# Step schedule of the convolution chunks across the projection loop

A Trainium2 kernel in Tile, reviewed for correctness before it was run.

## The reference

~~~python
import math
import jax, jax.numpy as jnp
from jax import lax
import numpy as np
D_MODEL = 1024
BATCH = 1
SEQ = 2048
DEPTH = 1
GRID_W = 64
CTX_LEN = 256
MIX_DIM = D_MODEL
ATT_DIM = MIX_DIM // 2
CONV_DIM = MIX_DIM - ATT_DIM
HEAD_DIM = 64
N_HEADS = ATT_DIM // HEAD_DIM
NA_ROWS = 8
NA_COLS = 16
CONV_WIDTH = 31
D_FF = 4 * D_MODEL
IN_PROJ_DIM = 3 * ATT_DIM + 2 * CONV_DIM
N_MOD = 6
ROPE_BASE = 10000.0
EPS = 1e-6
kernel_name = 'hymba_na_conformer_dit_block'
def rms_norm(x, g):
    xf = x.astype(jnp.float32)
    y = xf * lax.rsqrt(jnp.mean(xf * xf, axis=-1, keepdims=True) + EPS)
    return (y * g.astype(jnp.float32)).astype(x.dtype)
def modulate(h, shift, scale):
    return h * (1 + scale) + shift
def split_heads(t):
    b, l, _ = t.shape
    return t.reshape(b, l, N_HEADS, HEAD_DIM)
def split_proj(p):
    q = split_heads(p[..., :ATT_DIM])
    k = split_heads(p[..., ATT_DIM:2 * ATT_DIM])
    v = split_heads(p[..., 2 * ATT_DIM:3 * ATT_DIM])
    u = p[..., 3 * ATT_DIM:]
    return q, k, v, u
def rope_half(xh, pos):
    n_pairs = xh.shape[-1] // 2
    inv_freq = ROPE_BASE ** (-jnp.arange(n_pairs, dtype=jnp.float32) / n_pairs)
    ang = pos.astype(jnp.float32)[:, None] * inv_freq[None, :]
    cos = jnp.cos(ang)[None, :, None, :]
    sin = jnp.sin(ang)[None, :, None, :]
    x1 = xh[..., :n_pairs].astype(jnp.float32)
    x2 = xh[..., n_pairs:].astype(jnp.float32)
    return jnp.concatenate([x1 * cos - x2 * sin, x2 * cos + x1 * sin], axis=-1).astype(xh.dtype)
def axial_rope(x, row_pos, col_pos):
    half = HEAD_DIM // 2
    return jnp.concatenate([rope_half(x[..., :half], row_pos),
                            rope_half(x[..., half:], col_pos)], axis=-1)
def conformer_conv(u, kernel, bias, ln_g, ln_b):
    a, b = jnp.split(u, 2, axis=-1)
    h = a * jax.nn.sigmoid(b)
    pad = CONV_WIDTH // 2
    h = lax.conv_general_dilated(h, kernel[:, None, :].astype(h.dtype), window_strides=(1,),
                                 padding=[(pad, pad)], dimension_numbers=('NWC', 'WIO', 'NWC'),
                                 feature_group_count=CONV_DIM) + bias
    hf = h.astype(jnp.float32)
    mu = jnp.mean(hf, axis=-1, keepdims=True)
    var = jnp.mean(jnp.square(hf - mu), axis=-1, keepdims=True)
    hn = (hf - mu) * lax.rsqrt(var + EPS) * ln_g + ln_b
    return jax.nn.silu(hn).astype(u.dtype)
def sq_relu_mlp(h, w1, w2):
    return jnp.square(jax.nn.relu(h @ w1)) @ w2
def context_attention(q, k, v):
    b, lc = q.shape[0], q.shape[1]
    s = jnp.einsum('bqhd,bkhd->bhqk', q, k).astype(jnp.float32) * HEAD_DIM ** -0.5
    p = jax.nn.softmax(s, axis=-1).astype(v.dtype)
    o = jnp.einsum('bhqk,bkhd->bqhd', p, v)
    return o.reshape(b, lc, ATT_DIM)
def neighbourhood_attention(q_rot, q, k_rot, v, k_ctx, v_ctx, rpb):
    b, l, h, dh = q.shape
    rows = l // GRID_W
    kr = min(NA_ROWS, rows)
    scale = dh ** -0.5
    q_rot_g = q_rot.reshape(b, rows, GRID_W, h, dh).transpose(1, 0, 2, 3, 4)
    q_g = q.reshape(b, rows, GRID_W, h, dh).transpose(1, 0, 2, 3, 4)
    k_g = k_rot.reshape(b, rows, GRID_W, h, dh)
    v_g = v.reshape(b, rows, GRID_W, h, dh)
    row_start = np.clip(np.arange(rows) - kr // 2, 0, rows - kr).astype(np.int32)
    col_start = np.clip(np.arange(GRID_W) - NA_COLS // 2, 0, GRID_W - NA_COLS)
    col_idx = (col_start[:, None] + np.arange(NA_COLS)[None, :]).astype(np.int32)
    col_off = (col_idx - np.arange(GRID_W)[:, None] + (NA_COLS - 1)).astype(np.int32)
    rpb_cols = rpb[:, :, col_off]
    def one_row(args):
        qr_rot, qr, r, rs = args
        k_rows = lax.dynamic_slice_in_dim(k_g, rs, kr, axis=1)
        v_rows = lax.dynamic_slice_in_dim(v_g, rs, kr, axis=1)
        kw = k_rows[:, :, col_idx]
        vw = v_rows[:, :, col_idx]
        row_off = rs + jnp.arange(kr) - r + (NA_ROWS - 1)
        bias = rpb_cols[:, row_off].transpose(0, 2, 1, 3)
        s_win = jnp.einsum('bqhd,biqjhd->bhqij', qr_rot, kw).astype(jnp.float32) * scale
        s_win = (s_win + bias.astype(jnp.float32)[None]).reshape(b, h, GRID_W, kr * NA_COLS)
        s_ctx = jnp.einsum('bqhd,bchd->bhqc', qr, k_ctx).astype(jnp.float32) * scale
        p = jax.nn.softmax(jnp.concatenate([s_win, s_ctx], axis=-1), axis=-1).astype(v.dtype)
        p_win = p[..., :kr * NA_COLS].reshape(b, h, GRID_W, kr, NA_COLS)
        p_ctx = p[..., kr * NA_COLS:]
        return (jnp.einsum('bhqij,biqjhd->bqhd', p_win, vw)
                + jnp.einsum('bhqc,bchd->bqhd', p_ctx, v_ctx))
    out = lax.map(one_row, (q_rot_g, q_g, jnp.arange(rows, dtype=jnp.int32), jnp.asarray(row_start)))
    return out.transpose(1, 0, 2, 3, 4).reshape(b, l, h * dh)
def setup_inputs(seed: int = 0) -> dict:
    key = jax.random.key(seed)
    ks = jax.random.split(key, 18)
    n = jax.random.normal
    return {
        'x': n(ks[0], (BATCH, SEQ, D_MODEL), jnp.float32),
        'c': n(ks[1], (BATCH, D_MODEL), jnp.float32),
        'ctx': n(ks[2], (BATCH, CTX_LEN, D_MODEL), jnp.float32),
        'c_ctx': n(ks[3], (D_MODEL,), jnp.float32),
        'w_ada': n(ks[4], (DEPTH, D_MODEL, N_MOD * D_MODEL), jnp.float32) * (0.5 * D_MODEL ** -0.5),
        'b_ada': 0.02 * n(ks[5], (DEPTH, N_MOD * D_MODEL), jnp.float32),
        'norm1_g': 1.0 + 0.02 * n(ks[6], (DEPTH, D_MODEL), jnp.float32),
        'norm2_g': 1.0 + 0.02 * n(ks[7], (DEPTH, D_MODEL), jnp.float32),
        'w_in': n(ks[8], (DEPTH, D_MODEL, IN_PROJ_DIM), jnp.float32) * D_MODEL ** -0.5,
        'dw_kernel': n(ks[9], (DEPTH, CONV_WIDTH, CONV_DIM), jnp.float32) * CONV_WIDTH ** -0.5,
        'dw_bias': 0.02 * n(ks[10], (DEPTH, CONV_DIM), jnp.float32),
        'conv_ln_g': 1.0 + 0.02 * n(ks[11], (DEPTH, CONV_DIM), jnp.float32),
        'conv_ln_b': 0.02 * n(ks[12], (DEPTH, CONV_DIM), jnp.float32),
        'rpb': 0.5 * n(ks[13], (DEPTH, N_HEADS, 2 * NA_ROWS - 1, 2 * NA_COLS - 1), jnp.float32),
        'w_out': n(ks[14], (DEPTH, MIX_DIM, D_MODEL), jnp.float32) * MIX_DIM ** -0.5,
        'w_mlp1': n(ks[15], (DEPTH, D_MODEL, D_FF), jnp.float32) * D_MODEL ** -0.5,
        'w_mlp2': n(ks[16], (DEPTH, D_FF, D_MODEL), jnp.float32) * D_FF ** -0.5,
        'final_g': 1.0 + 0.02 * n(ks[17], (D_MODEL,), jnp.float32),
    }
def reference(x, c, ctx, c_ctx, w_ada, b_ada, norm1_g, norm2_g, w_in, dw_kernel, dw_bias,
              conv_ln_g, conv_ln_b, rpb, w_out, w_mlp1, w_mlp2, final_g):
    l = x.shape[1]
    t = jnp.arange(l, dtype=jnp.int32)
    row_pos = t // GRID_W
    col_pos = t % GRID_W
    silu_c = jax.nn.silu(c)
    silu_cc = jax.nn.silu(c_ctx)[None]
    for i in range(DEPTH):
        last = i == DEPTH - 1
        mod_x = (silu_c @ w_ada[i] + b_ada[i])[:, None, :]
        mod_c = (silu_cc @ w_ada[i] + b_ada[i])[:, None, :]
        sh1, sc1, g1, sh2, sc2, g2 = jnp.split(mod_x, N_MOD, axis=-1)
        csh1, csc1, cg1, csh2, csc2, cg2 = jnp.split(mod_c, N_MOD, axis=-1)
        hx = modulate(rms_norm(x, norm1_g[i]), sh1, sc1)
        hc = modulate(rms_norm(ctx, norm1_g[i]), csh1, csc1)
        qx, kx, vx, ux = split_proj(hx @ w_in[i])
        if last:
            kvc = hc @ w_in[i][:, ATT_DIM:3 * ATT_DIM]
            kc, vc = split_heads(kvc[..., :ATT_DIM]), split_heads(kvc[..., ATT_DIM:])
        else:
            qc, kc, vc, uc = split_proj(hc @ w_in[i])
        qx_rot = axial_rope(qx, row_pos, col_pos)
        kx_rot = axial_rope(kx, row_pos, col_pos)
        attn_x = neighbourhood_attention(qx_rot, qx, kx_rot, vx, kc, vc, rpb[i])
        conv_x = conformer_conv(ux, dw_kernel[i], dw_bias[i], conv_ln_g[i], conv_ln_b[i])
        x_new = x + g1 * (jnp.concatenate([attn_x, conv_x], axis=-1) @ w_out[i])
        hx2 = modulate(rms_norm(x_new, norm2_g[i]), sh2, sc2)
        x_new = x_new + g2 * sq_relu_mlp(hx2, w_mlp1[i], w_mlp2[i])
        if not last:
            attn_c = context_attention(qc, kc, vc)
            conv_c = conformer_conv(uc, dw_kernel[i], dw_bias[i], conv_ln_g[i], conv_ln_b[i])
            ctx = ctx + cg1 * (jnp.concatenate([attn_c, conv_c], axis=-1) @ w_out[i])
            hc2 = modulate(rms_norm(ctx, norm2_g[i]), csh2, csc2)
            ctx = ctx + cg2 * sq_relu_mlp(hc2, w_mlp1[i], w_mlp2[i])
        x = x_new
    return rms_norm(x, final_g)
_drawn_inputs = setup_inputs
def setup_inputs(seed=0):
    import zlib
    import numpy as np
    out = dict(_drawn_inputs(seed))
    spreads = {}
    factors = {'ctx': 3.104,
     'norm1_g': 8.0,
     'norm2_g': 15.718,
     'dw_bias': 24.769,
     'conv_ln_g': 36.202,
     'conv_ln_b': 39.105,
     'rpb': 7.564,
     'final_g': 22.438}
    for name, (base, spread) in spreads.items():
        noise = np.random.default_rng([zlib.crc32(name.encode()), seed]).standard_normal(out[name].shape)
        drawn = base * np.exp(spread * noise) if base else spread * noise
        out[name] = __import__('jax').numpy.asarray(drawn.astype(out[name].dtype))
    for name, factor in factors.items():
        out[name] = (out[name] * factor).astype(out[name].dtype)
    return out
~~~

## The kernel before

This version produced NaN or inf:

~~~text
NonfiniteError: cv_d_71 has 45056 nan elements, 34.375%
~~~

Parts that the change does not touch are left out, as marked.

~~~python
from collections import deque
from contextlib import ExitStack
import numpy as np
import concourse.bass as bass
import concourse.tile as tile
from concourse import mybir
from concourse.masks import make_identity
from concourse._compat import with_exitstack
F32 = mybir.dt.float32
F32R = mybir.dt.float32r
BF16 = mybir.dt.bfloat16
AF = mybir.ActivationFunctionType
ALU = mybir.AluOpType
PSUM = bass.MemoryType.PSUM
DRAM = bass.MemoryType.DRAM
P = 128
D = 1024
S = 2048
CTX = 256
ROWS, W = 32, 64
HD = 64
FF = 4096
CW = 31
PAD = CW // 2
NKR, NKC = 8, 16
NEG = -1e30
EPS = 1e-6
KD = D // P
TB = 4
BLK = 1024
NB = S // BLK
CL = P - CW + 1
NCB = -(-S // CL)
HR = CL * (NCB - 1) + P
@with_exitstack
def hybrid_layer(ctx: ExitStack, tc: tile.TileContext, a: dict, out: bass.AP):
    nc = tc.nc
    TE, VE, SE, GE, SY = nc.tensor, nc.vector, nc.scalar, nc.gpsimd, nc.sync
    const = ctx.enter_context(tc.tile_pool(name="const", bufs=1))
    ring = ctx.enter_context(tc.tile_pool(name="ring", bufs=1))
    ps = ctx.enter_context(tc.tile_pool(name="ps", bufs=1, space=PSUM))
    dr = ctx.enter_context(tc.tile_pool(name="dr", bufs=1, space=DRAM))
    pall = ps.tile([P, 4096], F32, name="pall")
# ... lines 44 to 48 left out
    def raw(name, dt=F32):
        return ring.tile([P, 1024], dt, tag="R", bufs=4, name=name)
    def wtile(name):
        return ring.tile([P, 1024], F32R, tag="W", bufs=8, name=name)
    n_t = [0]
    def ttile(name, pool=None):
# ... lines 55 to 57 left out
        return pool.tile([P, 4096], F32R, tag="T", bufs=2, name=name)
    def gtile(shape, dt, name):
        return ring.tile(shape, dt, tag="G", bufs=4, name=name)
# ... lines 61 to 75 left out
    q_d = dr.tile([4, 2, 2, P, S], F32, name="q_d")
    k_d = dr.tile([4, P, S + CTX], F32, name="k_d")
    VW = ROWS * 40
    v_d = dr.tile([2 * VW + CTX, 2 * 512], F32, name="v_d")
    at_d = dr.tile([4, 2, P, S], F32, name="at_d")
    cv_d = dr.tile([4, P, S], F32, name="cv_d")
    h_d = dr.tile([HR, 512], F32, name="h_d")
    xn_d = dr.tile([S, D], F32, name="xn_d")
    xm_d = dr.tile([S - TB * P, D], F32, name="xm_d")
    xc_d = dr.tile([CTX, D], F32, name="xc_d")
    g_d = dr.tile([3, D], F32, name="g_d")
    rp_d = dr.tile([120, 96], F32, name="rp_d")
    ZL = 120 * 96 + 96
    z_d = dr.tile([32 * ZL + 16384], F32, name="z_d")
    tf_d = dr.tile([8, 2, 32, 15 * 40], F32, name="tf_d")
    ti_d = dr.tile([8, 2, 32, 14 * 40], F32, name="ti_d")
    bias_d = [dr.tile([16, 4, 32, n], F32, name=f"bias_d{i}") for i, n in enumerate((320, 440, 320))]
    ident = const.tile([P, P], F32, name="ident")
    ones = const.tile([P, P], F32, name="ones")
    epst = const.tile([P, 1], F32, name="epst")
    vcol = const.tile([P, 8], F32, name="vcol")
    sil = const.tile([P, 16], F32, name="sil")
    rst = const.tile([P, 16], F32, name="rst")
    tbp = ExitStack()
    tb_ = tbp.enter_context(tc.tile_pool(name="tb", bufs=1))
    ip = ExitStack()
    pa = ip.enter_context(tc.tile_pool(name="pa", bufs=1))
# ... lines 103 to 115 left out
    def x_tile(name):
        return pa.tile([P, D], F32, tag="x", bufs=4, name=name)
# ... lines 118 to 129 left out
    vrow = gtile([8, P], F32, "vrow")
    for i, nm in enumerate(("conv_ln_g", "conv_ln_b")):
        SY.dma_start(vrow[4 * i:4 * i + 4, :], kp(a[nm][0]))
    load_wada(1, 1)
    x0 = [x_tile(f"x0_{i}") for i in range(4)]
    gb = pa.tile([P, D], F32, tag="H", bufs=3, name="gb")
# ... lines 136 to 152 left out
    silh = pa.tile([P, KD, P], F32R, tag="cos", name="silh")
    sill = pa.tile([P, KD, P], F32R, tag="sin", name="sill")
# ... lines 155 to 172 left out
    def norm_mod(tiles, A, B, name, sq=None):
        n = len(tiles)
        ss = pa.tile([P, 4], F32, tag="ss", bufs=2, name=name + "ss")
        for i, xt in enumerate(tiles):
            jk = gtile([P, D], BF16, f"{name}j{i}")
            SE.activation(jk, xt, AF.Square, accum_out=ss[:, i:i + 1])
# ... lines 179 to 194 left out
    Ar = pa.tile([P, D], F32, name="Ar")
    Br = pa.tile([P, D], F32, name="Br")
    Ac = pa.tile([P, D], F32, tag="acc", bufs=2, name="Ac")
    Bc = pa.tile([P, D], F32, tag="acc", bufs=2, name="Bc")
    T0 = new_T("t00")
    ss0 = pa.tile([P, 4], F32, tag="ss", bufs=2, name="ss0")
# ... lines 201 to 221 left out
    def bias_start():
# ... lines 223 to 226 left out
        bt_["cm"] = pa.tile([64, 40], F32, name="cm")
# ... lines 228 to 306 left out
    BGP = -1000
    def pump(nv, npool):
        for i, (q, n) in enumerate(((bg, nv), (bgp, npool))):
            credit[i] = credit.get(i, 0) + n
            while q and credit[i] > 0:
# ... lines 312 to 318 left out
    def conv_loads():
        br = pa.tile([P, 512], F32, name="cbias")
# ... lines 321 to 331 left out
    def conv_tables():
        ab = pa.tile([P, 2, 512], F32, name="cab")
# ... lines 334 to 338 left out
        hl = pa.tile([P, 2, P + 2 * CL], F32R, name="chl")
# ... lines 340 to 344 left out
    class Conv:
# ... lines 346 to 348 left out
        def load(self):
            self.w = pa.tile([P, 2, 512], F32R, tag="H", bufs=3, name=f"cw{self.i}")
# ... lines 351 to 354 left out
        def fwd(self):
# ... lines 356 to 359 left out
            self.yh = pa.tile([P, 2, 512], F32R, tag="H", bufs=3, name=f"cyh{i}")
            self.yl = pa.tile([P, 2, 512], F32R, tag="H", bufs=3, name=f"cyl{i}")
            SE.copy(self.yh, y)
            VE.tensor_tensor(self.yl, y, f(self.yh), ALU.subtract)
        def inv(self):
# ... lines 365 to 368 left out
            self.o = pa.tile([CL, 512], F32, tag="acc", bufs=2, name=f"co{i}")
            st = pa.tile([CL, 10], F32, tag="cst", bufs=2, name=f"cst{i}")
# ... lines 371 to 375 left out
        def turn(self):
            i, o = self.i, cvc["ps"]
            cx = pa.tile([P, 4, CL], F32, tag="ccx", bufs=1, name=f"ccx{i}")
            for k in range(4):
                TE.transpose(o[:, k * CL:(k + 1) * CL], self.o[:, k * P:(k + 1) * P], ident[:CL, :CL])
            for k in range(4):
                SE.activation(cx[:, k, :], o[:, k * CL:(k + 1) * CL], AF.Silu, bias=lnb[:, k:k + 1],
                              scale=lng[:, k:k + 1])
            SY.dma_start(cv_d[:, :, self.t0:self.t0 + self.n].rearrange("k p n -> p k n"), cx[:, :, 0:self.n])
    cvs = [Conv(i) for i in range(NCB)]
    now = [0]
    def conv_at(d):
        i = ENTER.get(now[0] - d)
        if i is not None:
            (Conv.inv, Conv.turn)[d - 1](cvs[i])
    def conv_end():
        i = ENTER.get(now[0])
        if i is not None:
            cvs[i].split()
            cvs[i].fwd()
        i = ENTER.get(now[0] + 1)
        if i is not None:
            cvs[i].load()
    def ada_chunk(ch):
        box = {}
        def load(i):
            n, k = i // KD, i % KD
            r = pa.tile([P, 512], F32, tag="wr", bufs=2, name=f"wr{ch}_{i}")
            SY.dma_start(r, wada[k * P:(k + 1) * P, ch * D + n * 512:ch * D + (n + 1) * 512])
            box[i] = r
        def step(i):
            if i == 0:
                box["a"] = pa.tile([P, D], F32, tag="ada", bufs=1, name=f"ada{ch}")
                load(0)
                return
            if i < 2 * KD:
                load(i)
            r = box.pop(i - 1)
            n, k = (i - 1) // KD, (i - 1) % KD
            acc = box["a"][:, n * 512:(n + 1) * 512]
            if k == 0:
                VE.tensor_scalar(acc, r, sil[:, 0:1], None, ALU.mult)
            else:
                VE.scalar_tensor_tensor(acc, r, sil[:, k:k + 1], acc, ALU.mult, ALU.add)
            if i == 2 * KD:
                box["b"] = pa.tile([1, D], F32, tag="m1", bufs=2, name=f"br{ch}")
                SY.dma_start(box["b"], a["b_ada"][:, ch * D:(ch + 1) * D])
                pe_todo.append(finish)
        def finish():
            acc = box["a"]
            pg = psA(f"pg{ch}")
            for n in range(2):
                TE.matmul(pg[0:1, n * 512:(n + 1) * 512], ones[:, 0:1], acc[:, n * 512:(n + 1) * 512],
                          start=True, stop=True)
            br = box["b"]
            VE.tensor_tensor(br, pg[0:1, :], br, ALU.add)
            row = {2: 0, 4: 1, 3: 2}[ch]
            if ch == 4:
                gr = gtile([1, D], F32, "gr")
                SY.dma_start(gr, a["norm2_g"])
                VE.scalar_tensor_tensor(br, br, 1.0, gr, ALU.add, ALU.mult)
            SY.dma_start(g_d[row:row + 1, :], br)
        return [(0.6, lambda i=i: step(i)) for i in range(2 * KD + 1)]
    TH = [T0, None]
    def x_half(b, hf):
        tiles = []
        for i in range(4):
            if b == 0 and i < 2:
                xt = pa.tile([P, D], F32, tag="H", bufs=3, name=f"x{b}{hf}{i}")
            elif b == 0 and i == 2:
                xt = pa.tile([P, D], F32, tag="m1", bufs=2, name=f"x{b}{hf}{i}")
            elif b == 0:
                xt = pa.tile([P, D], F32, tag="ada", bufs=1, name=f"x{b}{hf}{i}")
            else:
                xt = x_tile(f"x{b}{hf}{i}")
            t0 = b * BLK + hf * 512 + i * P
            SY.dma_start(xt, xin[t0:t0 + P, :])
            tiles.append(xt)
        return tiles
    def norm_half(tiles, b, hf):
        scale, shift = norm_mod(tiles, Ar, Br, f"n{b}{hf}")
        for i in range(4):
            scale(i)
            shift(i, VE if b and hf and i % 2 else GE)
        return tiles
    def trans_half(tiles, b, hf, which=range(4)):
        if which[0] == 0:
            TH[hf] = new_T(f"t{b}{hf}")
        for i in which:
            sl = slice(i * P, (i + 1) * P)
            trans(tiles[i], TH[hf][0][:, :, sl], TH[hf][1][:, :, sl], f"tr{b}{hf}{i}")
    groups = []
    for b in range(NB):
        for ct in range(4):
            groups.append((b, "u", ct, [(1536 + ct * P, P), (2048 + ct * P, P)]))
        for sec in range(2):
            for gq in range(2):
                groups.append((b, "qk"[sec], gq, [(sec * 512 + gq * 256, 256)]))
        for gv in range(2):
            groups.append((b, "v", gv, [(1024 + gv * 256, 256)]))
    pend = {}
    tabs = {}
    cth = []
    def ctxT(k, sl):
        return cth[k // 4][:, k % 4, sl], cth[2 + k // 4][:, k % 4, sl]
    def rope_store(b, sec, gq, hf, pt):
        nm = f"{b}{sec}{gq}{hf}"
        cosT, sinT = tabs[b]
        tok = b * BLK + hf * 512
        ps2 = pt.rearrange("p (j n) -> p j n", j=2)
        sw = gtile([P, 2, 512], F32, "sw" + nm)
        m1 = pa.tile([P, 2, 512], F32, tag="m1", bufs=2, name="m1" + nm)
        cs = cosT[:, hf * 512:(hf + 1) * 512].unsqueeze(1).broadcast_to([P, 2, 512])
        sn = sinT[:, hf * 512:(hf + 1) * 512].unsqueeze(1).broadcast_to([P, 2, 512])
        VE.stream_shuffle(sw, ps2, [(i + 16) % 32 for i in range(32)])
        if sec == "k":
            VE.scalar_tensor_tensor(m1, ps2, HD ** -0.5, cs, ALU.mult, ALU.mult)
            VE.scalar_tensor_tensor(sw, sw, HD ** -0.5, sn, ALU.mult, ALU.mult)
            GE.tensor_tensor(m1, m1, sw, ALU.add)
            for j in range(2):
                SY.dma_start(k_d[gq * 2 + j][:, tok:tok + 512], m1[:, j, :])
            return
        VE.tensor_tensor(m1, ps2, cs, ALU.mult)
        for u, src in ((0, ps2), (1, m1)):
            if u == 1:
                GE.tensor_tensor(sw, sw, sn, ALU.mult)
                GE.tensor_tensor(m1, m1, sw, ALU.add)
            h = gtile([P, 2, 512], F32R, f"qh{nm}{u}")
            l = gtile([P, 2, 512], F32R, f"ql{nm}{u}")
            for j in range(2):
                for g in range(2):
                    sv = src[:, j, g * 256:(g + 1) * 256].rearrange("p (r h c) -> p h r c", r=4, h=2)
                    hv, lv = (t[:, j, g * 256:(g + 1) * 256].rearrange("p (h r c) -> p h r c", r=4, h=2) for t in (h, l))
                    SE.copy(hv, sv)
                    (VE if u == 0 else GE).tensor_tensor(lv, sv, f(hv), ALU.subtract)
            for hd in range(2):
                for z, t in ((0, h), (1, l)):
                    SY.dma_start(q_d[gq * 2:gq * 2 + 2, hd, u, z * 64:z * 64 + 64, tok:tok + 512].rearrange(
                        "j p n -> p j n"), f(t)[hd * 64:hd * 64 + 64])
    def v_tiles(gets, row, wget, gv, nm):
        pt = psA("pv" + nm)
        for i, get in enumerate(gets):
            for k in range(KD):
                lh, ll = get(k)
                rh, rl = wget(k, slice(0, 256))
                mm3(pt[:, i * 512:i * 512 + 256], lh, ll, rh, rl, k == 0, k == KD - 1)
        vt = gtile([P, 2, 4, 2, HD], F32R, "vt" + nm)
        for i in range(2):
            pr = pt[:, i * 512:i * 512 + 256].rearrange("p (h d) -> p h d", h=4)
            SE.copy(vt[:, i, :, 0, :], pr)
            VE.tensor_tensor(vt[:, i, :, 1, :], pr, f(vt)[:, i, :, 0, :], ALU.subtract)
        cols = slice(gv * 512, (gv + 1) * 512)
        vf = f(vt).rearrange("p i h s d -> p i (h s d)")
        if row is None:
            SY.dma_start(v_d[2 * VW:2 * VW + CTX, cols].rearrange("(i p) n -> p i n", p=P), vf)
            return
        def store():
            for w in range(2):
                for r in range(2):
                    dst = v_d[w * VW:(w + 1) * VW, cols].rearrange("(r c) n -> c r n", c=40)
                    SY.dma_start(dst[:, row + r:row + r + 3:2, :], vf[r * 64 + w * 24:r * 64 + w * 24 + 40])
        if gv == 1 and row >= ROWS - 8:
            v_last.append(store)
        else:
            store()
    square(2)
    square(3)
    rstd_of(ss0[:, 2:4], ss0[:, 2:4])
    wnext = load_win(groups[0][3], "w0")
    def in_order(start, engines):
        last = {}
        for i in nc.cur_bb.bb.instructions[start:]:
            if i.engine in last:
                tc.add_manual_dep(i, last[i.engine], mybir.DependencyInfo(
                    mybir.DependencyClass.NoSync, mybir.DependencyReason.DATA), reason="in_order")
            if i.engine in engines:
                last[i.engine] = i.name
    def first_x(i):
        trans(x0[i], T0[0][:, :, i * P:(i + 1) * P], T0[1][:, :, i * P:(i + 1) * P], f"tr0{i}")
    scale0(2)
    scale0(3)
    HV = [slice(0, 512), slice(512, 1024)]
    for h in HV:
        SE.copy(Br[0:64, h], pm[0][0:64, h])
        VE.tensor_copy(Br[64:128, h], pm[0][0:64, h])
        VE.tensor_tensor(x0[0][:, h], x0[0][:, h], Br[:, h], ALU.add)
    for o in (0, 64):
        SE.copy(Bc[o:o + 64, :], pm[0][64:128, :])
    VE.tensor_tensor(x0[1], x0[1], Br, ALU.add)
    first_x(0)
    first_x(1)
    for i in range(2, 4):
        VE.tensor_tensor(x0[i], x0[i], Br, ALU.add)
    row_A(Ac, 64, 64)
    free_ps.extend(pm_held)
    first_x(2)
    first_x(3)
    mix0 = Mix(0, lambda nm: gtile([P, 1024], F32, nm), None)
    NG = len(groups)
    G0 = NG // NB
    NS0 = 2 * G0
    ENTER = {n: i for i, n in enumerate([*range(12, 20), 22, 24, *range(27, 30), *range(31, 39)])}
    assert len(ENTER) == NCB
    BR0 = G0 + 4
    adas = {ch: ada_chunk(ch) for ch in (2, 3, 4)}
    ADA = {G0 - 1: 2, G0: 3, G0 + 2: 4}
    RATE = {"u": (5.2, 6), "q": (5.2, 4), "k": (5.2, 4), "v": (5.2, 6)}
    xt1 = xd = None
    wgets = {0: wnext}
    v_last = []
    def before(gi):
        nonlocal xt1, xd
        b, kind, idx, _ = groups[gi]
        wget = wgets[gi]
        if gi == 0:
            xt1 = norm_half(x_half(0, 1), 0, 1)
        if kind == "u" and idx == 0:
            cosT = pa.tile([P, BLK], F32, tag="cos", name=f"cos{b}")
            sinT = pa.tile([P, BLK], F32, tag="sin", name=f"sin{b}")
            SY.dma_start(cosT, a["cos_t"][:, b * BLK:(b + 1) * BLK])
            SY.dma_start(sinT, a["sin_t"][:, b * BLK:(b + 1) * BLK])
            tabs[b] = (cosT, sinT)
        if b == NB - 1 and kind == "q":
            xd = pa.tile([P, D], F32, tag="ada", bufs=1, name=f"xd{idx}")
            SY.dma_start(xd, xc_d[idx * P:(idx + 1) * P, :])
        if b == NB - 1 and kind == "v":
            v_tiles([lambda k, t=t: ctxT(k, slice(t * P, (t + 1) * P)) for t in range(2)], None,
                    wget, idx, f"c{idx}")
    def half(gi, hf):
        b, kind, idx, _ = groups[gi]
        wget = wgets[gi]
        thv, tlv = TH[hf] if TH[hf] else (None, None)
        if kind == "u":
            ct = idx
            pt = psA(f"pu{b}{ct}{hf}")
            for t in range(4):
                if t % 2 == 0:
                    conv_at(2 - t // 2)
                for k in range(KD):
                    wh, wl = wget(k, slice(0, 2 * P))
                    sl = slice(t * P, (t + 1) * P)
                    mm3(pt[:, t * 256:(t + 1) * 256], thv[:, k, sl], tlv[:, k, sl], wh, wl, k == 0, k == KD - 1)
            sg = gtile([P, 4, P], F32, f"sg{b}{ct}{hf}")
            p4 = pt.rearrange("p (t j c) -> p t j c", t=4, j=2)
            SE.activation(sg, p4[:, :, 1, :], AF.Sigmoid)
            VE.tensor_tensor(sg, p4[:, :, 0, :], sg, ALU.mult)
            t0 = PAD + b * BLK + hf * 512
            SY.dma_start(h_d[t0:t0 + 512, ct * P:(ct + 1) * P].rearrange("(t p) c -> p t c", p=P), sg)
            conv_end()
        elif kind in "qk":
            pt = psA(f"p{kind}{b}{idx}{hf}")
            for j in range(2):
                conv_at(2 - j)
                for k in range(KD):
                    lh, ll = wget(k, slice(j * P, (j + 1) * P))
                    mm3(pt[:, j * 512:(j + 1) * 512], lh, ll, thv[:, k, :], tlv[:, k, :], k == 0, k == KD - 1)
            rope_store(b, kind, idx, hf, pt)
            conv_end()
        else:
            for t2 in range(2):
                def getter(tt, thv=thv, tlv=tlv):
                    sl = slice(tt * P, (tt + 1) * P)
                    return lambda k: (thv[:, k, sl], tlv[:, k, sl])
                row = (b * BLK + hf * 512 + t2 * 256) // W
                conv_at(2 - t2)
                if idx == 1 and hf == 1 and b + 1 < NB:
                    trans_half(pend["x"], b + 1, 0, (2 * t2, 2 * t2 + 1))
                v_tiles([getter(2 * t2), getter(2 * t2 + 1)], row, wget, idx, f"{b}{idx}{hf}{t2}")
            conv_end()
        if gi == 1 and hf == 0:
            trans_half(xt1, 0, 1)
            in_order(n_start, (VE.engine, SE.engine, GE.engine))
        if kind == "v" and idx == 1 and b + 1 < NB and hf == 1:
            TH[1] = None
            pend["x"] = x_half(b + 1, 1)
        if b > 0 and kind == "u" and idx == 0 and hf == 0:
            norm_half(pend["x"], b, 1)
        if b + 1 < NB and kind == "q" and idx == 1 and hf == 0:
            norm_half(pend["x"], b + 1, 0)
        if b > 0 and kind == "u" and idx == 1 and hf == 0:
            trans_half(pend.pop("x"), b, 1)
        if gi == 0 and hf == 1:
            ts_ = []
            for i in range(2):
                xt = x_tile(f"xc{i}")
                SY.dma_start(xt, cin[i * P:(i + 1) * P, :])
                ts_.append(xt)
            scale, shift = norm_mod(ts_, Ac, Bc, "nc")
            for i in range(2):
                scale(i)
                shift(i)
                SY.dma_start(xc_d[i * P:(i + 1) * P, :], ts_[i])
        if gi == G0 - 2 and hf == 1:
            bias_start()
            bias_end()
        if G0 <= gi < G0 + 4:
            bias_head((gi - G0) * 2 + hf)
        if gi == 1 and hf == 1:
            conv_loads()
        if gi == 2 and hf == 1:
            conv_tables()
        if hf == 0 and BR0 <= gi < BR0 + 4:
            bias_rows(gi - BR0)
        todo, pe_todo[:] = list(pe_later), list(pe_todo)
        pe_later[:], pe_todo[:] = list(pe_todo), []
        for fn in todo:
            fn()
        if kind == "v" and idx == 1 and b + 1 < NB:
            pass
        else:
            pump(*RATE[kind])
    def after(gi):
        nonlocal cth
        b, kind, idx, _ = groups[gi]
        wget = wgets[gi]
        if kind == "q" and idx == 0 and b + 1 < NB:
            pend["x"] = x_half(b + 1, 0)
        if gi in ADA:
            bg.extend(adas[ADA[gi]])
        if b == NB - 1 and kind == "u" and idx == 3:
            cth = [pa.tile([P, 4, 256], F32R, tag="x", bufs=4, name=f"ct{i}") for i in range(4)]
        if b == NB - 1 and kind == "q":
            i = idx
            xt = xd
            pt = psA(f"ctp{i}")
            for k in range(KD):
                TE.transpose(pt[:, k * P:(k + 1) * P], xt[:, k * P:(k + 1) * P], ident)
            for kq in range(2):
                pv_ = pt[:, kq * 512:(kq + 1) * 512].rearrange("p (k n) -> p k n", k=4)
                dh, dl = cth[kq][:, :, i * P:(i + 1) * P], cth[2 + kq][:, :, i * P:(i + 1) * P]
                SE.copy(dh, pv_)
                VE.tensor_tensor(dl, pv_, f(dh), ALU.subtract)
        if b == NB - 1 and kind == "k":
            pt = psA(f"pck{idx}")
            for j in range(2):
                for k in range(KD):
                    lh, ll = wget(k, slice(j * P, (j + 1) * P))
                    ch_, cl_ = ctxT(k, slice(0, 256))
                    mm3(pt[:, j * 512:j * 512 + 256], lh, ll, ch_, cl_, k == 0, k == KD - 1)
            kk_ = gtile([P, 2, 256], F32, f"kc{idx}")
            SE.activation(kk_, pt.rearrange("p (j n) -> p j n", j=2)[:, :, 0:256], AF.Copy, scale=HD ** -0.5)
            for j in range(2):
                SY.dma_start(k_d[idx * 2 + j][:, S:S + CTX], kk_[:, j, :])
    KT, RAW = {}, {}
    THIRD = ((0, 342), (342, 684), (684, 1024))
    def load_k(pr, hd, hf):
        r = raw(f"kr{pr}{hd}{hf}")
        for z in range(2):
            SY.dma_start(r[z * 64:z * 64 + 64], k_d[pr][hd * 64:hd * 64 + 64, hf * 1024:(hf + 1) * 1024])
        RAW["k", pr, hd, hf] = r
    def k_h(pr, hd, hf, lo=0, hi=1024):
        if (pr, hd) not in KT:
            KT[pr, hd] = ttile(f"kt{pr}{hd}")
        VE.tensor_copy(KT[pr, hd][:, hf * 1024 + lo:hf * 1024 + hi], RAW["k", pr, hd, hf][:, lo:hi])
    def k_l(pr, hd, hf, lo=0, hi=1024, eng=GE):
        kt, o = KT[pr, hd], hf * 1024
        eng.tensor_tensor(kt[:, 2048 + o + lo:2048 + o + hi], RAW["k", pr, hd, hf][:, lo:hi],
                          f(kt)[:, o + lo:o + hi], ALU.subtract)
        if hi == 1024:
            RAW.pop(("k", pr, hd, hf))
    steps = []
    for g0 in range(0, NG, NG // NB):
        steps += [(g0, 0), (g0 + 1, 0), (g0, 1), (g0 + 1, 1)]
        steps += [(gi, hf) for gi in range(g0 + 2, g0 + NG // NB) for hf in range(2)]
    steps[-4:] = [(NG - 2, 0), (NG - 1, 0), (NG - 2, 1), (NG - 1, 1)]
    for i, (gi, hf) in enumerate(steps):
        now[0] = i
        for nxt, nh in steps[i + 1:i + 3]:
            if nh == 0 and nxt not in wgets and len(wgets) < 2:
                wgets[nxt] = load_win(groups[nxt][3], f"w{nxt}")
        if hf == 0:
            before(gi)
        half(gi, hf)
        if hf == 1:
            after(gi)
            del wgets[gi]
        if i >= len(steps) - 3:
            for hd in range(2):
                if i < len(steps) - 1:
                    load_k(0, hd, i - len(steps) + 3)
                if i >= len(steps) - 2:
                    k_h(0, hd, i - len(steps) + 2)
                    k_l(0, hd, i - len(steps) + 2)
    while bg or bgp or pe_todo or pe_later:
        pump(1, 1)
        todo, pe_todo[:], pe_later[:] = pe_later + pe_todo, [], []
        for fn in todo:
            fn()
    free_ps.extend(cvc["held"])
    ip.close()
    w_out = a["w_out"][0]
    w1 = a["w_mlp1"][0]
    w2 = a["w_mlp2"][0]
    wo = {}
    def load_wo(i):
        n, kh = i // 2, i % 2
        def src(rv):
            return [(rv, w_out[kh * 512:(kh + 1) * 512, n * 256:(n + 1) * 256].rearrange("(k p) n -> p k n", p=P))]
        wo[i] = split_w(src, 4, f"wo{i}", VE)
    SC0 = 480
    SE_ = SC0 + CTX
    at = ExitStack()
    ap = at.enter_context(tc.tile_pool(name="ap", bufs=1, reuse_waits="tile"))
    KC, VC, QT, VT, BT = {}, {}, {}, {}, {}
# ... lines 780 to 787 left out
    def load_kc(pr):
        vc = ap.tile([P, 2, 2, P], F32R, tag="vc", bufs=2, name=f"vc{pr}")
        SY.dma_start(f(vc), v_d[2 * VW:2 * VW + CTX, pr * 256:(pr + 1) * 256].rearrange("(c p) (h s) -> p c h s", p=P, h=2))
        VC[pr] = vc
        for hd in range(2):
            r = ap.tile([P, 256], F32, tag="kcr", bufs=2, name=f"kcr{pr}{hd}")
# ... lines 794 to 796 left out
    def kc_h(pr, hd):
        KC[pr, hd] = ap.tile([P, 2, 256], F32R, tag="kc", bufs=4, name=f"kc{pr}{hd}")
# ... lines 799 to 828 left out
    def load_q(pr, hf, g):
        q = ap.tile([P, 2, 2, P], F32R, tag="q", bufs=4, name=f"q{pr}{hf}{g}")
# ... lines 831 to 840 left out
    def load_v(pr, hf, g):
        for key, r, n in chunks(hf, g)[0]:
# ... lines 843 to 847 left out
            VT[key] = v = ap.tile([P, 2, P], F32R, tag="vo" if own else "v", bufs=8 if own else 12,
# ... lines 849 to 851 left out
    bias_t = deque(ring.tile([P, 1024], F32, tag="W", bufs=8, name=f"bias{i}") for i in range(8))
# ... lines 853 to 866 left out
    score_t = deque(ap.tile([P, SE_], F32, name=f"sb{i}") for i in range(7))
# ... lines 868 to 871 left out
    TW = psA("tw", held)
    TX = psA("tx", held)
    groups_ = [(pr, hf, g) for pr in range(4) for g in range(8) for hf in range(2)]
    NP = len(groups_)
# ... lines 876 to 888 left out
    def addmax(p, hd):
# ... lines 890 to 895 left out
        mn = ap.tile([P, 1], F32, tag="mn", bufs=4, name=f"mn{p}_{hd}")
# ... lines 897 to 899 left out
    def expo(p, hd):
        d = st_[p, hd]
        c0, pb = d["c0"], d["pb"]
        d["sm"] = ap.tile([P, 1], F32, tag="sm", bufs=4, name=f"sm{p}_{hd}")
        SE.activation(pb[:, c0:SE_], pb[:, c0:SE_], AF.Exp, bias=d["mn"], scale=-1.0, accum_out=d["sm"])
    def recip(p, hd):
        d = st_[p, hd]
        d["ri"] = ap.tile([P, 1], F32, tag="ri", bufs=4, name=f"ri{p}_{hd}")
# ... lines 908 to 928 left out
    TC = TX[:, 0:512].rearrange("p (c n) -> p c n", c=4)
# ... lines 930 to 934 left out
    def ctx_h(p):
        st_[p, "pc"] = pc = ap.tile([P, 4, 2, P], F32R, tag="pc", bufs=2, name=f"pc{p}")
# ... lines 937 to 940 left out
    def pvm(p, hd):
# ... lines 942 to 944 left out
        o = TX[:, 512 + hd * 256:768 + hd * 256]
        for ch, (key, _, n) in enumerate(d["ch"][0]):
            TE.matmul(o, VT[(pr, *key)][0:n, hd, :], pw[0:n, ch, :, :], start=(ch == 0), stop=False)
        for ch in range(2):
            TE.matmul(o, vc[:, ch, hd, :], pc[:, 2 * hd + ch, :, :], start=False, stop=(ch == 1))
    def out_b(p):
        st_.pop((p, "pc"))
        st_[p, "ob"] = ob = ap.tile([P, 2, 256], F32, tag="ob", bufs=1, name=f"ob{p}")
        SE.copy(ob, TX[:, 512:1024].rearrange("p (j n) -> p j n", j=2))
    def fold(p):
        pr, hf, g = groups_[p]
        ob = st_.pop((p, "ob")).rearrange("p h (s r c) -> p h s r c", s=2, r=4)
        if hf == 0:
            st_["ao"] = ap.tile([P, 2, 4, W], F32, tag="ao", bufs=2, name=f"ao{p}")
# ... lines 959 to 964 left out
    OPS = {"C": ctx_h, "c": ctx_l, "X": tr_ctx, "B": out_b, "F": fold,
# ... lines 966 to 970 left out
    CYCLE = (
# ... lines 972 to 976 left out
    NEED = {"X": [("N0", 0), ("N1", 0), ("c", 1)], "C": [("X", 0), ("V0", 2), ("V1", 2)], "c": [("C", 0)],
# ... lines 978 to 1067 left out
    xq = ctx.enter_context(tc.tile_pool(name="xq", bufs=1, reuse_waits="tile"))
    XN = TB * 64
    def new_X(b):
        return {n + z: xq.tile([P, kt, XN], F32R, tag=n + z, bufs=1, name=f"x{n}{z}{b}")
                for z in "hl" for n, kt in (("a", 8), ("b", 4), ("t", 16))}
    XOP = {"11": ("a", 0), "21": ("a", 4), "22": ("b", 0), "t1": ("t", 0), "t2": ("t", 4), "t3": ("t", 8),
# ... lines 1074 to 1095 left out
    mp = ctx.enter_context(tc.tile_pool(name="mp", bufs=1, reuse_waits="tile"))
    def tmp(name):
        return mp.tile([P, D], F32, tag="tmp", bufs=2, name=name)
    def row(name):
        return mp.tile([P, D], F32, tag="row", bufs=3, name=name)
    def acc(name):
        return mp.tile([P, D], F32, tag="ac", bufs=TB, name=name)
    def stile(shape, name):
        return mp.tile(shape, F32, tag="s", bufs=3, name=name)
    def xs_tile(name):
        return mp.tile([P, 2, 4, 64], F32, tag="xs", bufs=2, name=name)
    def ctile(name):
        return mp.tile([P, 2, 2, XN], F32, tag="c", bufs=1, name=name)
# ... lines 1109 to 1112 left out
    HK = 5
# ... lines 1114 to 1120 left out
    X = new_X(0)
# ... lines 1122 to 1127 left out
    for t in range(16):
# ... lines 1129 to 1133 left out
        pp = psA(f"po{t}")
        for ni, n in enumerate((2, 3, 0, 1) if t < 15 else (0, 1, 2, 3)):
            for k in range(KD):
                wh, wl = wo[n * 2 + k // 4]
# ... lines 1138 to 1179 left out
    NC = FF // 256
    NBL = S // (TB * P)
    CX = [NC - 1] * (NBL - 1) + [NC - 3]
# ... lines 1183 to 1269 left out
    def second(b, c, hid, w2s):
        for tt in range(TB):
# ... lines 1272 to 1295 left out
            if c == NC - 1:
                ss = mp.tile([P, 1], F32, tag="ssf", bufs=2, name=f"ssf{t}")
# ... lines 1298 to 1301 left out
    def last_tile(t, po_, ac):
        ss = mp.tile([P, 2], F32, tag="ssl", bufs=1, name="ssl")
        hs = [slice(n * 512, (n + 1) * 512) for n in range(2)]
        for n, h in enumerate(hs):
            VE.tensor_tensor(ac[:, h], po_[:, h], ac[:, h], ALU.add)
            SE.activation(po_[:, h], ac[:, h], AF.Square, accum_out=ss[:, n:n + 1])
# ... lines 1308 to 1314 left out
    for i, (b, c) in enumerate(steps):
# ... lines 1316 to 1328 left out
        if c == NC - 1 and b + 1 < NBL:
            X = new_X(b + 1)
# ... lines 1331 to 1339 left out
_INS = ['x', 'c', 'ctx', 'c_ctx', 'w_ada', 'b_ada', 'norm1_g', 'norm2_g', 'w_in', 'dw_kernel', 'dw_bias',
# ... lines 1341 to 1370 left out
def kernel(**inputs):
# ... lines 1372 to 1379 left out
    for name, arr in named.items():
        arrays[f"in_{name}"] = arr
        args[name] = nc.dram_tensor(f"in_{name}", arr.shape, _mybir.dt.from_np(arr.dtype), kind="ExternalInput").ap()
    out = nc.dram_tensor("out_0", (1, S, D), F32, kind="ExternalOutput").ap()
# ... lines 1384 to 1388 left out
~~~

## The change

The 21 depthwise-convolution chunks are spread over the 40 half-group steps of the input projection. Each chunk loads one step before its entry, splits and transforms at its entry, inverts one step later, then turns and stores to `cv_d` two steps later. The change moves the entry steps so that the last chunk enters at step 37 and its store falls on step 39, the last step of the loop. To keep 21 entries it uses step 26 in the second block, so chunks 10 to 20 each enter earlier than before.

~~~diff
--- before.py
+++ after.py
@@ -573,9 +573,9 @@
     mix0 = Mix(0, lambda nm: gtile([P, 1024], F32, nm), None)
     NG = len(groups)
     G0 = NG // NB
     NS0 = 2 * G0
-    ENTER = {n: i for i, n in enumerate([*range(12, 20), 22, 24, *range(27, 30), *range(31, 39)])}
+    ENTER = {n: i for i, n in enumerate([*range(12, 20), 22, 24, *range(26, 30), *range(31, 38)])}
     assert len(ENTER) == NCB
     BR0 = G0 + 4
     adas = {ch: ada_chunk(ch) for ch in (2, 3, 4)}
     ADA = {G0 - 1: 2, G0: 3, G0 + 2: 4}
~~~

## The check

The check is the build for the chip, then a run in the instruction-level simulator with its race detector on. The run must end, and the outputs must be finite and agree with the reference within bounds. The ways it can end:

A. it passes
B. a data race: two accesses to the same memory (SBUF, PSUM or DRAM) that nothing orders, a PSUM bank conflict among them
C. a semaphore race: a wait that different increments can meet, or an increment or clear that is not ordered with a wait and can change what the wait sees
D. deadlock or hang: instructions wait on each other for ever, whether the build finds the cycle, the simulator stops, or the run times out
E. NaN or inf turns up in an output or on the way
F. wrong values: finite, but they differ from the reference by more than the check allows
G. a read of memory that was never written or still holds another tile's data, or an access out of bounds
H. the build refuses the kernel: no space, an operand or instruction that the hardware rules do not allow, or a check of the builder such as low-precision accumulation
I. the chip stops the program with an error

## The review, before the run

**What the old failure was.** `CL` is 98 and `NCB` is 21, so chunk 20 covers tokens 1960 to 2047, which is 88 columns. The reported 45056 elements are 4·128·88, and 34.375% is 88/256. There are 20 groups and 40 steps, so `now` runs from 0 to 39. Chunk 20 entered at 38, was inverted at 39, and its `turn` would have needed step 40. Its part of `cv_d` was never stored.

**Tail after the change.** The last entry is 37. `conv_at(1)` inverts it at step 38 and `conv_at(2)` turns it at step 39. Both are "v" halves that call `conv_at(2 - t2)` for both values. All of `cv_d` now gets a writer. Safe.

**Count.** 8 + 2 + 4 + 7 = 21, so `assert len(ENTER) == NCB` holds.

**Slots and PSUM.** Runs of consecutive entries already existed (12 to 19), with the same order inside a step: turn of n-2, inv of n-1, split and fwd of n, load of n+1. Tag "H" (3 buffers), "acc", "cst" and "ccx" see no new pattern. The b == 0 `x_half` tiles in "H" belong to early steps. No new deadlock is visible.

**`h_d`: producer against load (least trusted).** Writers are the "u" halves: `h_d[t0:t0 + 512, ct * P:(ct + 1) * P]` with `t0 = PAD + b * BLK + hf * 512`. The reader is `Conv.load`, called from `conv_end` under `ENTER.get(now[0] + 1)`, one step before entry. Its DMA line is left out. Its name, the `self.w` allocation in it and the separate `split` indicate that it fetches rows 98·i to 98·i+127 of `h_d`.

The block 1 steps are:
- 20: (10,0), 21: (11,0), 22: (10,1), 23: (11,1).
- 24: (12,0), 25: (12,1), 26: (13,0), 27: (13,1).

Rows 1039 to 1550 (block 1, first half) are therefore complete in all four column blocks only after step 26, when group 13 (ct = 3) writes columns 384 to 511.

The chunks near the boundary:
- Chunk 9 (entry 24) reads rows 882 to 1009, all from block 0. Safe.
- Chunk 10 reads rows 980 to 1107, so it needs block 1 rows 1039 to 1107. The old entry 27 loaded it at the end of step 26, just after the last write. The new entry 26 loads it at the end of step 25, before `(13, 0)` has been traced.
- Chunk 11 (entry 27) loads at the end of step 26 and reads up to row 1205. Safe.
- Chunk 15 is the first to need second-half rows (up to 1597). It loads at the end of step 31, after step 27. Safe.

In chunk 10's load, 69 rows × 128 columns = 8832 of 65536 elements (about 13.5%) have no earlier writer. Tile orders accesses by program order. The step-26 store becomes a write after this read and waits for it, so the scheduler cannot repair the order. The visible code zeroes no interior rows of `h_d`; only the padding rows should need it.

**Which symptom.** This is ordered access, so it is not a race. Unwritten DRAM is NaN in the simulator. The earlier `cv_d` gap, also an unwritten part of a DRAM tile read by a later load, was reported as a nonfinite error. The same report is expected here, on `h_d`. If it were not caught at the load, the forward matmul would mix NaN into chunk 10's channels 384 to 511.

**Remaining doubt.** If the hidden lines put the DMA in `split`, it would come at the end of step 26 and be safe. The old value 27, exactly the first legal entry for a load one step early, argues against that.

A 5%, B 1%, C 0.5%, D 1.5%, E 83%, F 2%, G 6%, H 0.5%, I 0.5%.

Forecast: E.

## The result

The version produced NaN or inf.

~~~text
NonfiniteError: h_d_72 has 8832 nan elements, 13.4765625%
~~~

## The repair

A later version passed the same check. Against the failing version:

~~~diff
--- before.py
+++ after.py
@@ -568,19 +568,19 @@
         VE.tensor_tensor(x0[i], x0[i], Br, ALU.add)
     row_A(Ac, 64, 64)
     free_ps.extend(pm_held)
     first_x(2)
     first_x(3)
     mix0 = Mix(0, lambda nm: gtile([P, 1024], F32, nm), None)
     NG = len(groups)
     G0 = NG // NB
     NS0 = 2 * G0
-    ENTER = {n: i for i, n in enumerate([*range(12, 20), 22, 24, *range(26, 30), *range(31, 38)])}
+    ENTER = {n: i for i, n in enumerate([*range(12, 20), 22, 24, *range(27, 38)])}
     assert len(ENTER) == NCB
     BR0 = G0 + 4
     adas = {ch: ada_chunk(ch) for ch in (2, 3, 4)}
     ADA = {G0 - 1: 2, G0: 3, G0 + 2: 4}
     RATE = {"u": (5.2, 6), "q": (5.2, 4), "k": (5.2, 4), "v": (5.2, 6)}
     xt1 = xd = None
     wgets = {0: wnext}
     v_last = []
     def before(gi):
~~~

## Why

**The lines.** The fault is the new entry step 26 in `ENTER = {n: i for i, n in enumerate([*range(12, 20), 22, 24, *range(26, 30), *range(31, 38)])}`. The first ten values give chunks 0 to 9, so step 26 belongs to chunk 10. `conv_end` loads a chunk one step before its entry, by `i = ENTER.get(now[0] + 1)` and `cvs[i].load()`. Chunk 10 is therefore loaded at the end of step 25.

**What has been written by then.** Block 1 starts at step 20. Its "u" halves run as (10,0), (11,0), (10,1), (11,1), (12,0), (12,1), (13,0), (13,1) on steps 20 to 27. Each stores `h_d[t0:t0 + 512, ct * P:(ct + 1) * P]`. With `PAD` 15 and `BLK` 1024, the first half of block 1 covers rows 1039 to 1550. Its last column block, 384 to 511 (group 13, ct = 3), is stored on step 26, one step after the load.

**The message.** Chunk 10 starts at row 98·10 = 980, and a 128-row window ends at row 1107. Rows 1039 to 1107 are 69 rows, and one column block of 128 columns is missing in them. That gives 69·128 = 8832 elements. Out of 128·512 = 65536 this is 13.4765625%, which matches the tool in both count and percentage. The rest of `load` is left out, but these numbers fit a full 128 × 512 read that has the step-24 store before it and the step-26 store after it (the step-25 store writes rows from 1551 on, outside this window).

**Why it is not a race.** The framework orders accesses to a DRAM tile by the order in which the code issues them. The read comes first, and the step-26 store becomes a write after that read. The order is firm but wrong, and the simulator's NaN fill of unwritten memory exposes it.

**The repair.** One line changes: `*range(26, 30), *range(31, 38)` becomes `*range(27, 38)`.
- Chunk 10 moves from 26 to 27, so its load falls at the end of step 26. Inside `half`, `conv_end()` follows the `h_d` store, so the last missing column block is issued first. This cures the fault and does not merely silence the check.
- Chunks 11, 12 and 13 move to 28, 29 and 30, and chunks 14 to 20 keep steps 31 to 37. Filling step 30 keeps the count at 8 + 2 + 11 = 21 for `assert len(ENTER) == NCB`.
- The last entry stays at 37, so the last `turn` stays on step 39. That part cures the earlier `cv_d` failure, and the failing version already had it.

Chunk 15 is the first to need second-half rows (up to 1597). It still loads at the end of step 31, after the last "u" store on step 27.

**Not settled.** Why step 30 was empty in the two earlier versions does not appear. Filling it did no harm to the check. No run shows its effect on speed.

## On a chip

Yes. From the code, the load of chunk 10 is issued before the store of group 13's first half, so a chip would read whatever those 69 × 128 `h_d` elements held before and would compute wrong convolution outputs for tokens near the block boundary, perhaps without any error, unless those elements happened to hold the right values already. No chip run is shown.

## The review in hindsight

The review was right in both letter and cause. The deciding step was to list steps 20 to 27 as (group, half) pairs and set the window of chunk 10, rows 980 to 1107, against the last column block: "The new entry 26 loads it at the end of step 25, before `(13, 0)` has been traced." It also gave 8832 elements and 13.5% before the run.

The choice of E over G was sound too. It rested on the earlier `cv_d` report, where an unwritten part of a DRAM tile had appeared as a nonfinite error. The doubt that the DMA might sit in `split` was fair, since the rest of `load` and all of `split` are left out. The run closes it: a load issued at the end of step 26 would have found every row written. No real flaw stands out.

## What to carry to other kernels

When a schedule table is shifted to fix its tail, check the head of each stretch as well: for every consumer moved earlier, find the last producer of its whole window, in every column block and including overlap rows. Count the real issue step, because a prefetch one step ahead of entry makes the earliest legal entry one later than the producer's step, and that only when the load follows the store inside a step, as it does here. Automatic ordering follows the order of the code, so it cannot supply data whose store is issued after the load.
